# A change to a kernel

A Trainium2 kernel in Tile. Each change is traced through the code before it is run; then its result is given, and at the end why.

## The inputs

From the reference program:

~~~python
D_MODEL = 1024
BATCH = 1
SEQ = 256
DEPTH = 2
CHUNK = 64
D_POOL = D_MODEL // 4
POOL_WINDOWS = (2, 4, 8, 16)
N_POOL_GROUPS = len(POOL_WINDOWS)
POOL_GROUP = D_POOL // N_POOL_GROUPS
D_GMLP = 3 * D_MODEL // 8
GMLP_HEADS = 4
GMLP_HEAD_DIM = D_GMLP // GMLP_HEADS
GMLP_BLOCK = 128
D_CONV = D_MODEL - D_POOL - D_GMLP
CONV_WIDTH = 31
D_MIX = D_POOL + D_GMLP + D_CONV
D_IN = D_POOL + 2 * D_GMLP + 2 * D_CONV
D_FF = 2816
N_EXPERTS = 8
TOP_K = 2
D_FF_EXPERT = 3584
N_DENSE = (DEPTH + 1) // 2
N_MOE = DEPTH // 2
EPS = 1e-6
kernel_name = "hybrid_pool_gmlp_conv_moe_trunk"
_drawn_inputs = setup_inputs
def setup_inputs(seed: int = 0) -> dict:
    key = jax.random.key(seed)
    k = jax.random.split(key, 26)
    f32 = jnp.float32
    nrm = lambda kk, shape, s: jax.random.normal(kk, shape, f32) * s
    return {
        "x": nrm(k[0], (BATCH, SEQ, D_MODEL), 1.0),
        "norm1_g": 1.0 + nrm(k[1], (DEPTH, D_MODEL), 0.05),
        "w_in": nrm(k[2], (DEPTH, D_MODEL, D_IN), D_MODEL ** -0.5),
        "pool_w": nrm(k[3], (DEPTH, N_POOL_GROUPS, POOL_GROUP, POOL_GROUP), POOL_GROUP ** -0.5),
        "pool_scale": 1.0 + nrm(k[4], (DEPTH, D_POOL), 0.1),
        "gm_norm_g": 1.0 + nrm(k[5], (DEPTH, D_GMLP), 0.05),
        "gm_ws": nrm(k[6], (DEPTH, GMLP_HEADS, GMLP_BLOCK, GMLP_BLOCK), 0.5 * GMLP_BLOCK ** -0.5),
        "gm_b": 1.0 + nrm(k[7], (DEPTH, GMLP_HEADS, GMLP_BLOCK), 0.1),
        "conv_dw_w": nrm(k[8], (DEPTH, CONV_WIDTH, D_CONV), CONV_WIDTH ** -0.5),
        "conv_dw_b": nrm(k[9], (DEPTH, D_CONV), 0.02),
        "conv_ln_g": 1.0 + nrm(k[10], (DEPTH, D_CONV), 0.05),
        "conv_ln_b": nrm(k[11], (DEPTH, D_CONV), 0.02),
        "conv_pw_w": nrm(k[12], (DEPTH, D_CONV, D_CONV), D_CONV ** -0.5),
        "conv_pw_b": nrm(k[13], (DEPTH, D_CONV), 0.02),
        "w_out": nrm(k[14], (DEPTH, D_MIX, D_MODEL), D_MIX ** -0.5),
        "norm2_g": 1.0 + nrm(k[15], (DEPTH, D_MODEL), 0.05),
        "ffn_wg": nrm(k[16], (N_DENSE, D_MODEL, D_FF), D_MODEL ** -0.5),
        "ffn_wu": nrm(k[17], (N_DENSE, D_MODEL, D_FF), D_MODEL ** -0.5),
        "ffn_wd": nrm(k[18], (N_DENSE, D_FF, D_MODEL), D_FF ** -0.5),
        "moe_router": nrm(k[19], (N_MOE, D_MODEL, N_EXPERTS), D_MODEL ** -0.5),
        "moe_wg": nrm(k[20], (N_MOE, N_EXPERTS, D_MODEL, D_FF_EXPERT), D_MODEL ** -0.5),
        "moe_wu": nrm(k[21], (N_MOE, N_EXPERTS, D_MODEL, D_FF_EXPERT), D_MODEL ** -0.5),
        "moe_wd": nrm(k[22], (N_MOE, N_EXPERTS, D_FF_EXPERT, D_MODEL), D_FF_EXPERT ** -0.5),
        "final_g": 1.0 + nrm(k[23], (D_MODEL,), 0.05),
    }
def setup_inputs(seed=0):
    import zlib
    import numpy as np
    out = dict(_drawn_inputs(seed))
    spreads = {}
    factors = {}
    for name, (base, spread) in spreads.items():
        noise = np.random.default_rng([zlib.crc32(name.encode()), seed]).standard_normal(out[name].shape)
        drawn = base * np.exp(spread * noise) if base else spread * noise
        out[name] = __import__('jax').numpy.asarray(drawn.astype(out[name].dtype))
    for name, factor in factors.items():
        out[name] = (out[name] * factor).astype(out[name].dtype)
    return out
~~~

## The kernel

This version passes the check below. Parts that the changes do not touch are left out, as marked.

~~~python
from collections import deque
from contextlib import ExitStack
import numpy as np
import concourse.bass as bass
import concourse.tile as tile
from concourse import mybir
from concourse._compat import with_exitstack
F32 = mybir.dt.float32
F32R = mybir.dt.float32r
I32 = mybir.dt.int32
AF = mybir.ActivationFunctionType
ALU = mybir.AluOpType
AX = mybir.AxisListType
P = 128
D = 1024
S = 256
NT = 2
DEPTH = 2
KD = D // P
DC = 384
NCT = DC // P
HEADS = 4
HD = DC // HEADS
CW = 31
DPOOL = 256
DFF = 2816
NFC = DFF // 256
E = 8
DFE = 3584
NEC = DFE // 512
EPS = 1e-6
QW = 1024
WINDOWS = (2, 4, 8, 16)
HALO = 16
GROUPS = (("c0", 256), ("c1", 256), ("c2", 256), ("a", DPOOL), ("v", DC), ("u", DC))
LOOKAHEAD = 4
RAW = 2048
# ... lines 38 to 43 stand in the diff
FILL = [(11, 0), (4, 0), (1, 0), (21, 0), (0, 0), (0, 0), (18, 7), (0, 13), (0, 3), (11, 13), (1, 0), (0, 0), (0, 0), (0, 0), (3, 0), (6, 0), (99, 99)]
PC_DW = 0
PC_DWB = PC_DW + NCT * CW
PC_LNG = PC_DWB + NCT
PC_LNB = PC_LNG + NCT
PC_PWB = PC_LNB + NCT
PC_PS = PC_PWB + NCT
PC_GMB = PC_PS + 2
PC_N = PC_GMB + HEADS
CC_ID = 0
CC_TRI = CC_ID + P
CC_IOTA = CC_TRI + P
CC_LT = CC_IOTA + P
CC_N = CC_LT + E * E
CM_F = 0
CM_H = CM_F + 4 * P
CM_P = CM_H + 4 * HALO
CM_N = CM_P + 4 * HALO
class Stream:
    def __init__(self, load, split, chunks, slots):
        self.load, self.split = load, split
        self.pieces, self.units = [], []
        for ap, sizes, *more in chunks:
            whole = bool(more and more[0])
            per = more[1] if len(more) > 1 else max(1, RAW // max(sizes))
            at = 0
            for j in range(0, len(sizes), per):
                group = sizes[j:j + per]
                off = 0
                for n in group:
                    self.units.append((len(self.pieces), off, n, off + n == sum(group), whole))
                    off += n
                b, at0 = (ap, at) if len(ap.shape) == 2 else (ap[at // RAW], at % RAW)
                self.pieces.append(b[:, at0:at0 + off])
                at += off
        self.tiles, self.parts, self.slots = {}, {}, deque(slots)
        self.loaded = self.cut = self.used = self.freed = 0
    def mark(self):
        return dict(self.tiles), dict(self.parts), deque(self.slots), self.loaded, self.cut, self.used, self.freed
    def back(self, mark):
        tiles, parts, slots, self.loaded, self.cut, self.used, self.freed = mark
        self.tiles, self.parts, self.slots = dict(tiles), dict(parts), deque(slots)
    def loads(self, upto=None):
        while self.slots and self.loaded < min(len(self.pieces) if upto is None else upto, len(self.pieces)):
            self.tiles[self.loaded] = self.slots.popleft()
            self.load(self.tiles[self.loaded], self.pieces[self.loaded])
            self.loaded += 1
    def release(self, i):
        self.slots.append(self.tiles.pop(i))
        self.loads()
    def pump(self, ahead=LOOKAHEAD, pool=False):
        while self.cut < min(self.freed + ahead, len(self.units)):
            i, off, n, last, whole = self.units[self.cut]
            src = self.tiles[i][:, off:off + n]
            self.parts[self.cut] = src if whole else self.split(src, n, pool)
            self.cut += 1
            if last and not whole:
                self.release(i)
    def get(self):
        self.used += 1
        return self.parts.pop(self.used - 1)
    def done(self, pool=False):
        i, _, _, last, whole = self.units[self.freed]
        self.freed += 1
        if last and whole:
            self.release(i)
        self.pump(pool=pool)
@with_exitstack
def trunk_kernel(ctx, tc, x_in, w_in, w_out, ffn_gu, ffn_d, moe_g, moe_u, moe_d, router,
                 params, gains, gm_gain, gm_wsT, pool_w, conv_pw, consts, pool_m, out):
    nc = tc.nc
    PS = bass.MemoryType.PSUM
    con = ctx.enter_context(tc.tile_pool(name="con", bufs=1))
    raw = ctx.enter_context(tc.tile_pool(name="raw", bufs=1))
    spl = ctx.enter_context(tc.tile_pool(name="spl", bufs=LOOKAHEAD))
    acc = ctx.enter_context(tc.tile_pool(name="acc", bufs=4, space=PS))
    gup = ctx.enter_context(tc.tile_pool(name="gup", bufs=2, space=PS))
    tpp = ctx.enter_context(tc.tile_pool(name="tpp", bufs=2, space=PS))
    wk = ctx.enter_context(tc.tile_pool(name="wk", bufs=2))
    hp = ctx.enter_context(tc.tile_pool(name="hp", bufs=1))
    ctx.enter_context(tc.manual_schedule())
    V, A, G, T = nc.vector, nc.scalar, nc.gpsimd, nc.tensor
    ring = [raw.tile([P, RAW], F32, name="wraw%d" % i) for i in range(NRAW)]
    def load(w, src):
        nc.sync.dma_start(out=w[:, :src.shape[1]], in_=src)
    def split(src, n, pool):
        hi = spl.tile([P, QW], F32R, tag="whi", name="whi")
        lo = spl.tile([P, QW], F32R, tag="wlo", name="wlo")
        A.activation(hi[:, :n], src, AF.Copy)
        (G if pool else V).tensor_tensor(out=lo[:, :n], in0=src, in1=hi[:, :n], op=ALU.subtract)
        return hi, lo
    chunks = []
    for l in range(DEPTH):
        col = 0
        for _, width in GROUPS:
            n = QW // width * width
            chunks.append((w_in[l][:, col * KD:(col + width) * KD], [n] * (width * KD // n), False,
                           RAW // n if l or col > 256 else 1))
            col += width
        for i in range(2):
            chunks.append((w_out[l, i], [QW] * 4, i == 0))
        if l == 0:
            for c in range(NFC + 1):
                if c < NFC:
                    chunks.append((ffn_gu[c], [QW] * 4))
                if c:
# ... lines 150 to 163 stand in the diff
    A.dma_start(out=cst[:], in_=consts)
    ident = cst[:, CC_ID:CC_ID + P]
    tri = cst[:, CC_TRI:CC_TRI + P]
    iota1 = cst[:, CC_IOTA:CC_IOTA + P]
    x = con.tile([P, NT, D], F32, name="x")
    def load_x(t):
        for hf in range(2):
            nc.sync.dma_start(out=x[:, t, hf * 512:(hf + 1) * 512],
                              in_=x_in[t * P:(t + 1) * P, hf * 512:(hf + 1) * 512])
    par = con.tile([P, DEPTH, PC_N], F32, name="par")
    mh = con.tile([P, 1], F32, name="mh")
    V.memset(mh[:], -0.5)
    one = con.tile([P, 1], F32, name="one")
    V.memset(one[:], 1.0)
    ones = one[:].broadcast_to([P, P])
    rt = con.tile([P, KD, E], F32, name="rt")
    sel = con.tile([P, NT, E], F32, name="sel")
    gate = con.tile([P, NT, E], F32, name="gate")
    pos = con.tile([P, NT, E], F32, name="pos")
    def split_x(ps, hi, lo):
        A.activation(hi, ps, AF.Copy)
        V.tensor_tensor(out=lo, in0=ps, in1=hi, op=ALU.subtract)
    def mm3(ps, xh, xl, wh, wl, start, stop):
        T.matmul(ps, xh, wh, start=start, stop=False)
        T.matmul(ps, xh, wl, start=False, stop=False)
        T.matmul(ps, xl, wh, start=False, stop=stop)
    def mm_unit(ps, xh, xl, w, k0, n, width, last=KD, started=False):
        for kk in range(n):
            sl = slice(kk * width, (kk + 1) * width)
            k = k0 + kk
            mm3(ps, xh[:, k, :], xl[:, k, :], w[0][:, sl], w[1][:, sl],
                k == 0 and not started, k == last - 1)
    def rsqrt(dst, src, scalar1, op0):
        V.tensor_scalar(out=dst, in0=src, scalar1=scalar1, scalar2=EPS, op0=op0, op1=ALU.add)
        G.tensor_tensor(out=dst, in0=dst, in1=mh[:], op=ALU.pow)
    def gain(i):
        g = wk.tile([P, D], F32, tag="gain", name="gain", bufs=2)
        nc.sync.dma_start(out=g[:], in_=gains[i:i + 1, :].broadcast_to([P, D]))
        return g
    def transposes(src, n):
        ps = tpp.tile([P, 4, P], F32, tag="tp", name="tps")
        for j in range(n):
            T.transpose(ps[:, j, :], src[:, j * P:(j + 1) * P], ident)
        return ps
    def rms_start(t, hold=None):
        hs = hold[0][t] if hold else [wk.tile([P, 512], F32, tag="h", name="h", bufs=3) for _ in range(2)]
        return hs, wk.tile([P, 2], F32, tag="ss", name="ss"), hold and hold[1]
    def rms_half(t, hf, state, add=None):
        hs, ss, g = state
        sl = slice(hf * 512, (hf + 1) * 512)
        xs = x[:, t, sl]
        if add is not None:
            V.tensor_tensor(out=xs, in0=add[:], in1=xs, op=ALU.add)
        if g:
            V.tensor_tensor(out=hs[hf][:], in0=xs, in1=g[:, sl], op=ALU.mult)
        A.activation(add[:] if g else hs[hf][:], xs, AF.Square, scale=1.0 / 32.0, accum_out=ss[:, hf:hf + 1])
    def rms_root(state):
        ss = state[1]
        rsqrt(ss[:, 0:1], ss[:, 0:1], ss[:, 1:2], ALU.add)
    def rms_end(t, g, state):
        hs, ss, left = state
        if left:
            return hs, ss
        for hf in range(2):
            sl = slice(hf * 512, (hf + 1) * 512)
            V.scalar_tensor_tensor(out=hs[hf][:], in0=x[:, t, sl], scalar=ss[:, 0:1], in1=g[:, sl],
                                   op0=ALU.mult, op1=ALU.mult)
        return hs
    def rms(t, g, add=None, hold=None):
        state = rms_start(t, hold)
        for hf in range(2):
            rms_half(t, hf, state, add and add[hf])
        rms_root(state)
        return rms_end(t, g, state)
    def across(name, t, shape=(KD, P), dtype=F32R):
        return hp.tile([P, *shape], dtype, tag="%s%d" % (name, t), name=name)
    def flipper():
        hh, hl = [None] * NT, [None] * NT
        def put(t, hs):
            hh[t], hl[t] = across("hh", t), across("hl", t)
            for q in range(2):
                ps = transposes(hs[q], 4)
                split_x(ps[:], hh[t][:, 4 * q:4 * q + 4, :], hl[t][:, 4 * q:4 * q + 4, :])
        return hh, hl, put
# ... lines 248 to 265 left out
    def mixing(l, mx, hh, hl, second):
        pool = mx.pool
        tmp = lambda name: wk.tile([P, 512], F32, tag="h", name=name, bufs=3)
        small = lambda name: pool.tile([P, S], F32, tag="th", name=name, bufs=3)
        cb = pool.tile([P, NCT, CW - 1 + S], F32, name="cb")
        mix_f = pool.tile([P, NT, 4, P], F32, name="mixf")
        banks = [gup.tile([P, 2, S], F32, tag="gu", name="ps_conv") for _ in range(2)]
        sums = [banks[c % 2][:, c // 2, :] for c in range(NCT)]
        part = pool.tile([P, S], F32, name="part")
        waiting, side = [], []
        plan = iter(FILL)
        def fill():
            n, m = next(plan)
# ... lines 279 to 281 left out
            while n and any(q for _, q in waiting):
                c, q = max(((c, q) for c, q in waiting if q), key=lambda w: (w[0] % 2 != fill.last, len(w[1])))
                fill.last = c % 2
                q.pop(0)()
                n -= 1
        fill.last = None
        turn = [0]
        def done():
            W.done(pool=POOLED[min(turn[0], len(POOLED) - 1)] == "p")
            turn[0] += 1
# ... lines 292 to 309 left out
        def conv(c, n=0):
            rest = [lambda k=k: tap(c, k, n) for k in range(n, CW)]
            side.extend(lambda k=k: tap(c, k, n) for k in range(n))
            if n:
                side.append(lambda: waiting.append((c, rest)))
            else:
                waiting.append((c, rest))
# ... lines 317 to 329 left out
        pc = [acc.tile([P, 512], F32, tag="acc", name="ps_c") for _ in range(2)]
        us = [W.get() for _ in range(4)]
# ... lines 332 to 344 left out
        ps = acc.tile([P, 512], F32, tag="acc", name="ps_c")
        us = [W.get() for _ in range(2)]
# ... lines 347 to 358 left out
        pa = acc.tile([P, 512], F32, tag="acc", name="ps_a")
        us = [W.get() for _ in range(2)]
# ... lines 361 to 371 left out
        pv = [acc.tile([P, 512], F32, tag="acc", name="ps_v") for _ in range(NT)]
# ... lines 373 to 387 left out
        for t in range(NT):
            v = tmp("vn")[:, :DC]
            ss = pool.tile([P, 1], F32, tag="ssv", name="ssv", bufs=2)
# ... lines 391 to 394 left out
        pu = [acc.tile([P, 512], F32, tag="acc", name="ps_u") for _ in range(NT)]
        pz = [None] * NT
        for q in range(4):
# ... lines 398 to 401 left out
            if q == 0:
                fill()
                for t in range(NT):
                    v, ss = vn[t]
# ... lines 406 to 410 left out
                    pz[t] = acc.tile([P, 512], F32, tag="acc", name="ps_z")
# ... lines 412 to 423 left out
        po = [[acc.tile([P, 512], F32, tag="acc", name="ps_o") for _ in range(2)] for _ in range(NT)]
# ... lines 425 to 449 left out
        us = [W.get() for _ in range(4)]
# ... lines 451 to 454 left out
        ps = tpp.tile([P, 4, P], F32, tag="tp", name="ps_ct")
# ... lines 456 to 458 left out
    def conv_b(ps, mx, tmp):
        st = mx.pool.tile([P, 6], F32, tag="st", name="st", bufs=2)
        mv = mx.pool.tile([P, 2], F32, tag="mv", name="mv", bufs=2)
        pf = ps[:, :NCT, :].rearrange("p c s -> p (c s)")
        V.bn_stats(st[:], pf)
        V.bn_aggr(mv[:], st[:])
        V.tensor_scalar(out=mv[:, 1:2], in0=mv[:, 1:2], scalar1=EPS, scalar2=None, op0=ALU.add)
        G.tensor_tensor(out=mv[:, 1:2], in0=mv[:, 1:2], in1=mh[:], op=ALU.pow)
        xn = tmp("xn")[:, :DC]
        V.tensor_scalar(out=xn, in0=pf, scalar1=mv[:, 0:1], scalar2=mv[:, 1:2],
                        op0=ALU.subtract, op1=ALU.mult)
        return xn
    def conv_c(l, xn, tmp):
        ps = transposes(xn, NCT)
# ... lines 473 to 478 left out
        ps = tpp.tile([P, 4, P], F32, tag="tp", name="pps")
# ... lines 480 to 488 left out
    def pool_a(t, aS, cm, small):
        ps = tpp.tile([P, 512], F32, tag="tp", name="ps_m")
        for g in range(4):
            r, f = 64 * (g % 2), (g // 2) * P
            a = aS[t][:, g * 64:(g + 1) * 64]
            full, first, prev = (cm[:, m + g * n:m + (g + 1) * n]
# ... lines 495 to 504 left out
    def pool_b(l, t, dT, pbd, mix_f):
        ps = tpp.tile([P, 512], F32, tag="tp", name="ps_b")
        for c in range(2):
            T.matmul(ps[:, c * P:(c + 1) * P], pbd[:, c, :], dT[:, c * P:(c + 1) * P], start=True, stop=True)
        for c in range(2):
            sc = par[:, l, PC_PS + c:PC_PS + c + 1]
            A.activation(mix_f[:, t, c, :], ps[:, c * P:(c + 1) * P], AF.Copy, scale=sc)
    def ffn(ff, hh, hl, second, g_next):
        y = []
        def swish(gu):
            s = ff.tile([P, 256], F32, tag="silu", name="silu", bufs=4)
            A.activation(s[:], gu[:, :256], AF.Silu)
            V.tensor_tensor(out=s[:], in0=s[:], in1=gu[:, 256:], op=ALU.mult)
            return s
        def flip_act(s):
            ah = ff.tile([P, 2, P], F32R, tag="ah", name="ah", bufs=4)
            al = ff.tile([P, 2, P], F32R, tag="al", name="al", bufs=4)
            ps = transposes(s, 2)
            split_x(ps[:, :2, :], ah[:], al[:])
            return ah, al
        def down(c, t, j, a, u):
            for hf in range(2):
                sl = slice(hf * 512, (hf + 1) * 512)
                mm3(y[t][hf][:], a[0][:, j, :], a[1][:, j, :], u[0][:, sl], u[1][:, sl],
                    c == 0 and j == 0, c == NFC - 1 and j == 1)
        act = None
        for c in range(NFC):
            if c:
                gu = [gup.tile([P, 512], F32, tag="gu", name="ps_gu") for _ in range(NT)]
            else:
                gu = [acc.tile([P, 512], F32, tag="acc", name="ps_gu0") for _ in range(NT)]
            held = c in (0, NFC - 1)
            us = []
            for q in range(4):
                us.append(W.get())
                for t in range(1 if held else NT):
                    if c == 0 and q == 3:
                        second()
                    mm_unit(gu[t][:], hh[t], hl[t], us[q], 2 * q, 2, 512)
                if not held:
                    W.done()
                if c == 1 and q == 1:
                    act = [flip_act(s[t]) for t in range(NT)]
            if held:
                s0 = swish(gu[0])
                for q in range(4):
                    mm_unit(gu[1][:], hh[1], hl[1], us[q], 2 * q, 2, 512)
                    W.done()
                s = [s0, swish(gu[1])]
            else:
                s = [swish(gu[t]) for t in range(NT)]
            if c == 0:
                y += [[acc.tile([P, 512], F32, tag="acc", name="ffn_y") for _ in range(2)] for _ in range(NT)]
            if c == NFC - 1:
                break
            if act:
                for j in range(2):
                    u = W.get()
                    for t in range(NT):
                        down(c - 1, t, j, act[t], u)
                    W.done()
            if c:
                act = [flip_act(s[t]) for t in range(NT)]
        last = [flip_act(s[0])]
        us = [W.get() for _ in range(4)]
        def products(t, i):
            if i == 2 and t == 0:
                last.append(flip_act(s[1]))
            down(NFC - 2 + i // 2, t, i % 2, (act if i < 2 else last)[t], us[i])
        return products, y
    def boundary(products, ps, g, put, early, hold=None):
# ... lines 576 to 579 left out
        for i in range(4):
# ... lines 581 to 583 left out
            if i < 2:
                W.done(pool=i == 1)
            if early and i == 2:
                state = rms_start(1, hold)
                rms_half(1, 0, state, ps[1][0])
        if not early:
            state = rms_start(1, hold)
            rms_half(1, 0, state, ps[1][0])
        rms_half(1, 1, state, ps[1][1])
        rms_root(state)
        W.done()
        hs1 = rms_end(1, g, state)
        W.done()
        return hs0, hs1
    lt = cst[:, CC_LT:CC_LT + E * E].rearrange("p (a b) -> p a b", a=E)
    def logits(t, hh, hl, rts):
        ps = acc.tile([P, 512], F32, tag="acc", name="ps_r")
        for k in range(KD):
            T.matmul(ps[:, :2 * E], hh[t][:, k, :], rts[:, k, :], start=(k == 0), stop=False)
            T.matmul(ps[:, :2 * E], hl[t][:, k, :], rts[:, k, :], start=False, stop=(k == KD - 1))
        return ps
    def choose(t, ps, ss, mo):
        L = mo.tile([P, E], F32, tag="L", name="L", bufs=2)
        A.activation(L[:], ps[:, E:2 * E], AF.Copy)
        V.tensor_tensor(out=L[:], in0=ps[:, :E], in1=L[:], op=ALU.add)
        V.tensor_scalar(out=L[:], in0=L[:], scalar1=ss, scalar2=None, op0=ALU.mult)
        La = L[:].unsqueeze(2).broadcast_to([P, E, E])
        Lb = L[:].unsqueeze(1).broadcast_to([P, E, E])
        gt = mo.tile([P, E, E], F32, tag="gt", name="gt")
        eq = mo.tile([P, E, E], F32, tag="eq", name="eq")
        V.tensor_tensor(out=eq[:], in0=Lb, in1=La, op=ALU.is_equal)
        V.tensor_tensor(out=gt[:], in0=Lb, in1=La, op=ALU.is_gt)
        V.tensor_tensor(out=eq[:], in0=eq[:], in1=lt, op=ALU.mult)
        V.tensor_tensor(out=gt[:], in0=gt[:], in1=eq[:], op=ALU.add)
        rank = mo.tile([P, E], F32, tag="rank", name="rank", bufs=2)
        V.tensor_reduce(out=rank[:], in_=gt[:], axis=AX.X, op=ALU.add)
        V.tensor_scalar(out=sel[:, t, :], in0=rank[:], scalar1=2.0, scalar2=None, op0=ALU.is_lt)
        return L
    def places(t):
        ps = acc.tile([P, 512], F32, tag="acc", name="ps_p")
        T.matmul(ps[:, :E], tri, sel[:, t, :], start=True, stop=(t == 0))
        if t:
            T.matmul(ps[:, :E], ones, sel[:, 0, :], start=False, stop=True)
        V.scalar_tensor_tensor(out=pos[:, t, :], in0=ps[:, :E], scalar=1.0, in1=sel[:, t, :],
                               op0=ALU.add, op1=ALU.mult)
    def weigh_a(t, L, sv, vs):
        V.tensor_tensor(out=sv[:], in0=sel[:, t, :], in1=L[:], op=ALU.mult)
        V.tensor_reduce(out=vs[:], in_=sv[:], axis=AX.X, op=ALU.add)
        V.tensor_scalar(out=vs[:], in0=vs[:], scalar1=-0.5, scalar2=None, op0=ALU.mult)
    def weigh_b(t, L, sv, vs):
        A.activation(sv[:], L[:], AF.Tanh, bias=vs[:])
    def weigh_c(t, sv):
        V.tensor_scalar(out=sv[:], in0=sv[:], scalar1=0.5, scalar2=0.5, op0=ALU.mult, op1=ALU.add)
        V.tensor_tensor(out=gate[:, t, :], in0=sv[:], in1=sel[:, t, :], op=ALU.mult)
    def count(mo):
        ps = acc.tile([P, 512], F32, tag="acc", name="ps_n")
# ... lines 640 to 648 stand in the diff
        V.tensor_copy(mosti[:], most[:])
# ... lines 650 to 827 stand in the diff
                nc.sync.dma_start(out=out[t * P:(t + 1) * P, hf * 512:(hf + 1) * 512], in_=h[:])
    load_x(0)
    W.loads(1)
    g = gain(0)
    W.loads(2)
    load_x(1)
    mix_ctx = tc.tile_pool(name="mx0", bufs=1)
    mx = Mix()
    mx.pool = mix_ctx.__enter__()
    W.loads(4)
    small_loads(0, mx, 0)
    W.loads(6)
    small_loads(0, mx, 1)
    W.loads(NRAW)
    hh, hl, put = flipper()
    hs0 = rms(0, g)
    W.pump(1, pool=True)
    put(0, hs0)
    W.pump(2)
    state = rms_start(1)
    for hf in range(2):
        rms_half(1, hf, state)
    rms_root(state)
    W.pump(3)
    hs1 = rms_end(1, g, state)
    W.pump()
    gf = gain(DEPTH)
    products, ps = mixing(0, mx, hh, hl, lambda: put(1, hs1))
    hh, hl, put = flipper()
    hs0, hs1 = boundary(products, ps, gf, put, True)
    mix_ctx.__exit__(None, None, None)
    with tc.tile_pool(name="ff", bufs=2) as ff:
        g = gain(1)
        products, ps = ffn(ff, hh, hl, lambda: put(1, hs1), g)
        nc.sync.dma_start(out=rt[:], in_=router)
        hh, hl, put = flipper()
        hs0, hs1 = boundary(products, ps, g, put, False)
    mix_ctx = tc.tile_pool(name="mx1", bufs=1)
    mx = Mix()
    mx.pool = mix_ctx.__enter__()
    small_loads(1, mx, 0)
    small_loads(1, mx, 1)
    gf = gain(DEPTH + 1)
    products, ps = mixing(1, mx, hh, hl, lambda: put(1, hs1))
    mix_ctx.__exit__(None, None, None)
    mo = ctx.enter_context(tc.tile_pool(name="mo", bufs=1))
    tok = mo.tile([P, NT, D], F32, name="tok")
    hold = [[tok[:, t, hf * 512:(hf + 1) * 512] for hf in range(2)] for t in range(NT)], gf
    rts = mo.tile([P, KD, 2 * E], F32R, name="rts")
    split_x(rt[:], rts[:, :, :E], rts[:, :, E:])
    Ls, counts = [None] * NT, []
# ... lines 879 to 885 stand in the diff
        def scale(t):
            for h in hs[t]:
# ... lines 888 to 894 stand in the diff
        s = []
        for t in range(NT):
            ps = gup.tile([P, 512], F32, tag="gu", name="ps_gu0")
            for q in range(4):
                mm_unit(ps[:], hh[t], hl[t], us[q], 2 * q, 2, 512)
                if (t, q) in between:
                    f, *args = between[t, q]
                    f(*args)
                if t:
                    W.done(pool=q in (1, 2))
            s.append(wk.tile([P, 512], F32, tag="h", name="s", bufs=3))
            A.activation(s[t][:], ps[:], AF.Silu, scale=ss[t])
        return s
    def weighing():
        sv = [(mo.tile([P, E], F32, name="sv%d" % t), mo.tile([P, 1], F32, name="vs%d" % t)) for t in range(NT)]
        return [lambda: [weigh_a(t, Ls[t], *sv[t]) for t in range(NT)],
                lambda: [weigh_b(t, Ls[t], *sv[t]) for t in range(NT)],
                lambda: [weigh_c(t, sv[t][0]) for t in range(NT)]]
# ... lines 913 to 924 stand in the diff
def _blocks(w):
    *outer, p, n = w.shape
    return np.moveaxis(w.reshape(*outer, p, n // RAW, RAW), -2, -3)
def _consts():
    c = np.zeros((P, CC_N), np.float32)
    i = np.arange(P)
    c[:, CC_ID:CC_ID + P] = np.eye(P)
    c[:, CC_TRI:CC_TRI + P] = i[:, None] < i[None, :]
    c[:, CC_IOTA:CC_IOTA + P] = i[None, :] + 1
    a = np.arange(E)
    c[:, CC_LT:CC_LT + E * E] = (a[None, :] < a[:, None]).reshape(-1)
    return c
def _pool_matrices():
    c = np.zeros((P, CM_N), np.float32)
    i = np.arange(P)
    d = i[None, :] - i[:, None]
    for g, w in enumerate(WINDOWS):
# ... lines 942 to 948 left out
def _layout(i):
# ... lines 950 to 952 left out
    splits = np.split(a["w_in"], [DPOOL, DPOOL + DC, DPOOL + 2 * DC, DPOOL + 3 * DC], axis=2)
    parts = dict(zip(("a", "u", "v", "cv", "cg"), splits))
    for c in range(NCT):
        parts["c%d" % c] = np.concatenate([parts[n][:, :, c * P:(c + 1) * P] for n in ("cv", "cg")], axis=2)
    o["w_in"] = np.stack([np.concatenate(
        [_kxn(parts[n][l], KD).reshape(P, -1) for n, _ in GROUPS], axis=1) for l in range(DEPTH)])
    o["w_out"] = a["w_out"].reshape(DEPTH, KD, P, 2, 512).transpose(0, 2, 1, 3, 4)
    first = o["w_out"][:, :, :4].reshape(DEPTH, P, 2, 2, 2, 512).transpose(0, 1, 2, 4, 3, 5).reshape(DEPTH, P, -1)
    last = o["w_out"][:, :, 4:].transpose(0, 1, 3, 2, 4).reshape(DEPTH, P, -1)
    o["w_out"] = np.stack([_blocks(first), _blocks(last)], axis=1)
    g = a["ffn_wg"][0].reshape(KD, P, NFC, 1, 256)
    u = a["ffn_wu"][0].reshape(KD, P, NFC, 1, 256)
# ... lines 965 to 967 left out
    for n in ("moe_wg", "moe_wu"):
        o[n] = _blocks(a[n][0].reshape(E, KD, P, NEC, 512).transpose(0, 3, 2, 1, 4).reshape(E, NEC, P, 4096))
    o["moe_wd"] = _blocks(a["moe_wd"][0].reshape(E, NEC, 4, P, D).transpose(0, 1, 3, 2, 4).reshape(E, NEC, P, 4096))
    o["router"] = _kxn(a["moe_router"][0], KD)
    par = np.zeros((P, DEPTH, PC_N), np.float32)
    for l in range(DEPTH):
        par[:, l, PC_DW:PC_DWB] = a["conv_dw_w"][l].reshape(CW, NCT, P).transpose(2, 1, 0).reshape(P, -1)
        for n, c in (("conv_dw_b", PC_DWB), ("conv_ln_g", PC_LNG), ("conv_ln_b", PC_LNB), ("conv_pw_b", PC_PWB)):
            par[:, l, c:c + NCT] = a[n][l].reshape(NCT, P).T
        par[:, l, PC_PS:PC_PS + 2] = a["pool_scale"][l].reshape(2, P).T
        par[:, l, PC_GMB:PC_GMB + HEADS] = a["gm_b"][l].T
# ... lines 979 to 987 left out
def kernel(**inputs):
# ... lines 989 to 992 left out
    for name, a in _layout(inputs).items():
        arrays[f"in_{name}_dram"] = a
        args.append(nc.dram_tensor(f"in_{name}_dram", a.shape, mybir.dt.from_np(a.dtype), kind="ExternalInput").ap())
    args.append(nc.dram_tensor("out_0_dram", (S, D), F32, kind="ExternalOutput").ap())
# ... lines 997 to 1000 left out
~~~

## The check

Each version is built for the chip and then run in the instruction-level simulator with its race detector on. The run must end, and the outputs must be finite and agree with the reference within bounds. A version can fail by a data race, a semaphore race, a deadlock, NaN or inf, wrong values, a read of memory that it has not written, or a refusal by the build. The simulator fills memory that was never written with NaN and refuses most reads of bytes that still belong to an earlier tile. Tile gives a tile its slot at its first write; tiles of one tag take their slots in the order in which the code first writes them, while other ready work may be reordered; a deadlock over slots is found when the kernel is built.

## Change 1, to the kernel above

~~~diff
--- before.py
+++ after.py
@@ -38,6 +38,7 @@
 NRAW = 14
 HALF = 64
 QUARTER = 32
+CAP = HALF + QUARTER
 POOLED = 'vvvppppppvppvvvvppvvpp'
 ZQ = 3
 NSIDE = 12
@@ -150,14 +151,15 @@
                     chunks.append((ffn_d[c - 1], [QW] * 2))
     def expert_chunks(opening):
         ch = []
-        for e in range(E):
-            for c in range(NEC + 1):
-                end = e == E - 1 and c >= NEC - 1
-                per = 1 if end else 2
-                if c < NEC:
-                    ch += [(w[e, c], [QW] * 4, bool(e + c) or w is moe_u or not opening, per) for w in (moe_g, moe_u)]
-                if c:
-                    ch.append((moe_d[e, c - 1], [QW] * 3 + [512] * 2 if end and c == NEC else [QW] * 4, True, per))
+        last = E * NEC
+        for i in range(last + 1):
+            per = 1 if i >= last - 1 else 2
+            if i < last:
+                ch += [(w[i // NEC, i % NEC], [QW] * 4, bool(i) or w is moe_u or not opening, per)
+                       for w in (moe_g, moe_u)]
+            if i:
+                ch.append((moe_d[(i - 1) // NEC, (i - 1) % NEC], [QW] * 3 + [512] * 2 if i == last else [QW] * 4,
+                           True, per))
         return ch
     W = Stream(load, split, chunks + expert_chunks(True), ring)
     cst = con.tile([P, CC_N], F32, name="cst")
@@ -640,9 +642,7 @@
         for t in range(NT):
             T.matmul(ps[:, :E], ones, sel[:, t, :], start=(t == 0), stop=(t == NT - 1))
         many = mo.tile([P, E], I32, name="many")
-        over = mo.tile([P, E], F32, name="over")
-        V.tensor_scalar(out=over[:], in0=ps[:, :E], scalar1=HALF + QUARTER + 0.5, scalar2=None, op0=ALU.is_gt)
-        V.scalar_tensor_tensor(out=many[:], in0=ps[:, :E], scalar=HALF + 0.5, in1=over[:], op0=ALU.is_gt, op1=ALU.add)
+        V.tensor_scalar(out=many[:], in0=ps[:, :E], scalar1=HALF + 0.5, scalar2=None, op0=ALU.is_gt)
         most = mo.tile([P, 1], F32, name="most")
         V.tensor_reduce(out=most[:], in_=ps[:, :E], axis=AX.X, op=ALU.max)
         mosti = mo.tile([P, 1], I32, name="mosti")
@@ -650,178 +650,189 @@
         return many, mosti
     class Room:
         def __init__(self, mo):
-            self.mo = mo
             self.Sg = [mo.tile([P, NT, P], F32, name="Sg%d" % i) for i in range(2)]
-            self.ST = [mo.tile([P, NT, P], F32, name="ST%d" % i) for i in range(2)]
-            self.s = mo.tile([P, 512], F32, name="silu2")
-            self.ah = [mo.tile([P, 4, P], F32, name="eah%d" % i) for i in range(2)]
-            self.hx = mo.tile([P, 512], F32, name="hx")
-            self.xs = None
+            self.ST = [mo.tile([P, NT, P], F32R, name="ST%d" % i) for i in range(2)]
+            self.s = mo.tile([P, 3, P], F32, name="silu2")
+            self.ah = [mo.tile([P, 3, P], F32, name="eah%d" % i) for i in range(2)]
+            self.yl = mo.tile([P, 512], F32R, name="yl")
+            self.ys = None
         def take(self):
-            if self.xs is None:
+            if self.ys is None:
                 self.xs = [across("hh", i, dtype=F32) for i in range(2)]
-                self.ys = [across("hl", i, (512,), F32) for i in range(2)]
+                hl = [across("hl", i, (2, 512), F32) for i in range(2)]
+                self.ys = [h[:, 0, :] for h in hl]
+                self.hx = [h[:, 1, :] for h in hl] + [self.xs[0][:, q:q + 4, :].rearrange("p a b -> p (a b)") for q in (0, 4)]
                 for y in self.ys:
-                    V.memset(y[:], 0.0)
+                    V.memset(y, 0.0)
                 self.tp = [tpp.tile([P, 4, P], F32, tag="tp", name="ps_tp") for _ in range(2)]
                 self.gu = [gup.tile([P, 512], F32, tag="gu", name="ps_gu") for _ in range(2)]
-                self.y = [[acc.tile([P, 512], F32, tag="acc", name="ps_ye") for _ in range(2)] for _ in range(2)]
-    ENGINES = ((mybir.EngineType.PE, T), (mybir.EngineType.Activation, A), (mybir.EngineType.DVE, V),
-               (mybir.EngineType.SP, nc.sync))
+                self.gx, self.ux, self.y, self.yx = (acc.tile([P, 512], F32, tag="acc", name=name)
+                                                     for name in ("ps_gx", "ps_ux", "ps_y", "ps_yx"))
+                for b in (self.gx, self.ux, self.yx):
+                    V.memset(b[:, :256], 0.0)
     def experts(room, tok, W, gf, weighing=(), opening=None, counts=None):
         weighing = list(weighing)
         index = {}
         def reach(e):
-            if counts and e < E:
-                index[e] = {k: eng.value_load(counts[0][0:1, e:e + 1], min_val=0, max_val=2) for k, eng in ENGINES}
-        def places_of(e):
-            Sg = room.Sg[e % 2]
+            if counts:
+                index[e] = T.value_load(counts[0][0:1, e:e + 1])
+        def extra(e, do):
+            if counts:
+                with tc.If(index[e] > 0):
+                    do()
+            else:
+                do()
+        def gather(e):
+            Sg, ST = room.Sg[e % 2], room.ST[e % 2]
             for t in range(NT):
                 V.tensor_scalar(out=Sg[:, t, :], in0=iota1, scalar1=pos[:, t, e:e + 1],
                                 scalar2=None, op0=ALU.is_equal)
-        def gather(e, q):
-            Sg, xs, ps = room.Sg[e % 2], room.xs[e % 2], room.tp[1 - q]
-            for kk in range(4):
-                k = 4 * q + kk
-                for t in range(NT):
-                    T.matmul(ps[:, kk, :], tok[:, t, k * P:(k + 1) * P], Sg[:, t, :],
-                             start=(t == 0), stop=(t == NT - 1))
-            A.activation(xs[:, 4 * q:4 * q + 2, :], ps[:, :2, :], AF.Copy)
-            V.tensor_copy(xs[:, 4 * q + 2:4 * q + 4, :], ps[:, 2:, :])
-        def back(e):
-            ps = room.tp[1]
+            yield
+            xs = room.xs[e % 2]
+            for q in range(2):
+                ps = room.tp[q]
+                for kk in range(4):
+                    k = 4 * q + kk
+                    for t in range(NT):
+                        T.matmul(ps[:, kk, :], tok[:, t, k * P:(k + 1) * P], Sg[:, t, :],
+                                 start=(t == 0), stop=(t == NT - 1))
+                A.activation(xs[:, 4 * q:4 * q + 2, :], ps[:, :2, :], AF.Copy)
+                V.tensor_copy(xs[:, 4 * q + 2:4 * q + 4, :], ps[:, 2:, :])
+                yield
+            ps = room.tp[0]
             for t in range(NT):
-                T.transpose(ps[:, t, :], room.Sg[e % 2][:, t, :], ident)
-            A.activation(room.ST[e % 2][:], ps[:, :NT, :], AF.Copy)
-        def slots(part):
-            return slice(0, HALF) if part == 0 else slice(HALF + QUARTER * (part - 1), HALF + QUARTER * part)
-        def shape(part):
-            return (HALF, 256, 0) if part == 0 else (QUARTER, P, 256 + P * (part - 1))
-        def groups(ps, left, right, part, start, stop):
-            n, m, at = shape(part)
-            for r in range(P // n):
-                T.matmul(ps[n * r:n * (r + 1), at:at + m], left, right[:, m * r:m * (r + 1)],
-                         start=start and part == 0, stop=stop, skip_group_check=True)
-        def up(e, ps, parts, between=None):
+                T.transpose(ps[:, t, :], Sg[:, t, :], ident)
+            A.activation(ST[:], ps[:, :NT, :], AF.Copy)
+            reach(e)
+            yield
+        def wide(ps, at, left, right, start, stop):
+            for r in range(2):
+                T.matmul(ps[HALF * r:HALF * (r + 1), at:at + 256], left, right[:, 256 * r:256 * (r + 1)],
+                         start=start, stop=stop, skip_group_check=True)
+        def slim(ps, at, left, right, start, stop):
+            for r in range(4):
+                T.matmul(ps[QUARTER * r:QUARTER * (r + 1), at:at + P], left, right[:, P * r:P * (r + 1)],
+                         start=start, stop=stop, skip_group_check=True)
+        def up(e, us, ps, form, at):
             xs = room.xs[e % 2]
-            us = [W.get() for _ in range(4)]
-            for part in range(parts):
-                for k in range(KD):
-                    groups(ps, xs[:, k, slots(part)], us[k // 2][:, k % 2 * 512:(k % 2 + 1) * 512], part,
-                           k == 0, k == KD - 1)
-                    if part == parts - 1 and k % 2:
-                        W.done()
-                if between and part == 0:
-                    between()
-        def turned(ah, part, j):
-            return ah[:, j % 2, HALF * (j // 2):HALF * (j // 2 + 1)] if part == 0 else \
-                ah[:, part + 1, QUARTER * j:QUARTER * (j + 1)]
-        def down(c, ah, y, parts):
-            us = [W.get() for _ in range(4)]
-            for part in range(parts):
-                for j in range(4):
-                    for hf in range(2):
-                        groups(y[hf], turned(ah, part, j), us[j][:, hf * 512:(hf + 1) * 512], part,
-                               c == 0 and j == 0, False)
-                    if part == parts - 1:
-                        W.done()
-        def down_last(e, ah, y, parts):
-            end = e == E - 1
-            us = [W.get() for _ in range(4)]
-            for hf in range(2):
-                if hf and end:
-                    W.done()
-                    W.pump(2)
-                    us[3] = W.get()
-                for part in range(parts):
+            for k in range(KD):
+                form(ps, 0, xs[:, k, at], us[k // 2][:, k % 2 * 512:(k % 2 + 1) * 512], k == 0, k == KD - 1)
+        FIRST, LAST = slice(0, HALF), slice(HALF, HALF + QUARTER)
+        def silu(c):
+            s = room.s
+            A.activation(s[:, :2, :].rearrange("p a b -> p (a b)"), room.gu[0][:, :256], AF.Silu)
+            A.activation(s[:, 2, :], room.gx[:, :P], AF.Silu)
+        def times():
+            s = room.s
+            s0 = s[:, :2, :].rearrange("p a b -> p (a b)")
+            V.tensor_tensor(out=s0, in0=s0, in1=room.gu[1][:, :256], op=ALU.mult)
+            V.tensor_tensor(out=s[:, 2, :], in0=s[:, 2, :], in1=room.ux[:, :P], op=ALU.mult)
+        def turn(ah):
+            tp = room.tp[1]
+            for j in range(3):
+                T.transpose(tp[:, j, :], room.s[:, j, :], ident)
+            A.activation(ah[:, :1, :], tp[:, :1, :], AF.Copy)
+            V.tensor_copy(ah[:, 1:, :], tp[:, 1:3, :])
+        def down_first(c, ah, j, hf, w, stop):
+            wide(room.y, 256 * hf, ah[:, j % 2, HALF * (j // 2):HALF * (j // 2 + 1)], w,
+                 c + j + hf == 0, stop)
+        def down_last(c, ah, j, hf, w, stop):
+            slim(room.yx, P * hf, ah[:, 2, QUARTER * j:QUARTER * (j + 1)], w, c + j + hf == 0, stop)
+        def down(e, c, ah, us):
+            for part in range(2):
+                def do():
                     for j in range(4):
-                        w = us[j][:, hf * 512:(hf + 1) * 512] if j < 3 or not end else us[3][:]
-                        groups(y[hf], turned(ah, part, j), w, part, False, j == 3)
-                for part in range(parts):
-                    n, m, at = shape(part)
-                    for r in range(P // n):
-                        o, i = room.ys[hf][slots(part), m * r:m * (r + 1)], y[hf][n * r:n * (r + 1), at:at + m]
-                        if r % 2:
-                            A.activation(o, i, AF.Copy)
-                        else:
-                            V.tensor_copy(o, i)
-            for _ in range(4):
-                W.done()
-        def combine(e, hf, after=None):
+                        for hf in range(2):
+                            (down_last if part else down_first)(c, ah, j, hf, us[j][:, hf * 512:(hf + 1) * 512],
+                                                                c == NEC - 1 and j == 3)
+                extra(e, do) if part else do()
+        def cut_y(hf):
+            ys = room.ys[hf]
+            for slots, n, m, ps, at in ((FIRST, HALF, 256, room.y, 256 * hf), (LAST, QUARTER, P, room.yx, P * hf)):
+                for r in range(P // n):
+                    o, i = ys[slots, m * r:m * (r + 1)], ps[n * r:n * (r + 1), at:at + m]
+                    if r % 2:
+                        A.activation(o, i, AF.Copy)
+                    else:
+                        V.tensor_copy(o, i)
+            yh = wk.tile([P, 512], F32R, tag="h", name="yh", bufs=3)
+            yl = room.yl if hf else wk.tile([P, 512], F32R, tag="h", name="yl", bufs=3)
+            split_x(ys, yh[:], yl[:])
+            return yh, yl
+        def combine(e, hf, yh, yl, after=None):
             for t in range(NT):
                 ps = room.tp[t]
                 pf = ps[:].rearrange("p a b -> p (a b)")
-                T.matmul(pf, room.ST[e % 2][:, t, :], room.ys[hf][:], start=True, stop=True)
+                T.matmul(pf, room.ST[e % 2][:, t, :], yh[:], start=True, stop=False)
+                T.matmul(pf, room.ST[e % 2][:, t, :], yl[:], start=False, stop=True)
                 xs = x[:, t, hf * 512:(hf + 1) * 512]
                 V.scalar_tensor_tensor(out=xs, in0=pf, scalar=gate[:, t, e:e + 1], in1=xs,
                                        op0=ALU.mult, op1=ALU.add)
                 if after:
                     after(t, hf, ps)
-        def expert(e, parts, opened):
-            wide, y, s = 256 + P * (parts - 1), room.y[e % 2], room.s
-            turns = {}
-            def turn(c):
-                tp, ah = room.tp[c % 2], room.ah[c % 2]
-                for j in range(parts + 1):
-                    T.transpose(tp[:, j, :], s[:, j * P:(j + 1) * P], ident)
-                A.activation(ah[:, :1, :], tp[:, :1, :], AF.Copy)
-                V.tensor_copy(ah[:, 1:parts + 1, :], tp[:, 1:parts + 1, :])
+        coming = gather(0)
+        opened = opening(coming) if opening else None
+        room.take()
+        list(coming)
+        pend, late = None, 0
+        for e in range(E):
+            coming = gather(e + 1) if e + 1 < E else iter(())
             for c in range(NEC):
                 for i in range(2):
-                    if opened and c + i == 0:
+                    if opened and e + c + i == 0:
+                        for t in range(NT):
+                            wide(room.gu[0], 0, room.Sg[0][:, t, FIRST], opened[t], t == 0, t == NT - 1)
+                        for t in range(NT):
+                            slim(room.gx, 0, room.Sg[0][:, t, LAST], opened[t], t == 0, t == NT - 1)
+                        A.activation(room.s[:, :2, :].rearrange("p a b -> p (a b)"), room.gu[0][:, :256], AF.Copy)
+                        A.activation(room.s[:, 2, :], room.gx[:, :P], AF.Copy)
                         continue
-                    up(e, room.gu[i], parts, (lambda: turn(0)) if (c, i) == (1, 0) else None)
+                    us = [W.get() for _ in range(4)]
+                    up(e, us, room.gu[i], wide, FIRST)
+                    extra(e, lambda: up(e, us, (room.gx, room.ux)[i], slim, LAST))
+                    for _ in range(4):
+                        W.done()
                     if i == 0:
-                        A.activation(s[:, :wide], room.gu[0][:, :wide], AF.Silu)
-                V.tensor_tensor(out=s[:, :wide], in0=s[:, :wide], in1=room.gu[1][:, :wide], op=ALU.mult)
-                if c:
-                    down(c - 1, room.ah[(c - 1) % 2], y, parts)
-                    turn(c)
-                if c == 4 and e + 1 < E:
-                    places_of(e + 1)
+                        if c == 1 and e + c == 1:
+                            turn(room.ah[0])
+                        silu(c)
+                        if c == 1 and e:
+                            for hf in range(2):
+                                combine(e - 1, hf, *late[hf])
+                times()
+                if pend:
+                    us = [W.get() for _ in range(4)]
+                    down(*pend, us)
+                    for _ in range(4):
+                        W.done()
+                    if pend[1] == NEC - 1:
+                        late = [cut_y(hf) for hf in range(2)]
+                    turn(room.ah[c % 2])
+                if c > 1:
+                    next(coming, None)
                 if e == 0 and 1 < c < 2 + len(weighing):
                     weighing[c - 2]()
-            if e + 1 < E:
-                gather(e + 1, 0)
-            down_last(e, room.ah[(NEC - 1) % 2], y, parts)
-        def first():
-            places_of(0)
-        if opening:
-            opened = opening(first)
-        room.take()
-        if not opening:
-            first()
-        gather(0, 0)
-        reach(0)
-        reach(1)
-        gather(0, 1)
-        back(0)
-        if opening:
-            for part in range(3):
-                for t in range(NT):
-                    groups(room.gu[0], room.Sg[0][:, t, slots(part)], opened[t], part, t == 0, t == NT - 1)
-            A.activation(room.s[:], room.gu[0][:], AF.Copy)
-        for e in range(E):
-            if counts:
-                mark = W.mark()
-                for arm in tc.Switch(index[e], 3, hint="expert%d" % e if e else None):
-                    W.back(mark)
-                    expert(e, arm + 1, opening and e == 0)
-            else:
-                expert(e, 3, False)
-            if e + 1 < E:
-                if counts:
-                    tc.switch_hint(index[e + 1], 3, "expert%d" % (e + 1))
-                gather(e + 1, 1)
-                back(e + 1)
-                reach(e + 2)
-                for hf in range(2):
-                    combine(e, hf)
-        ss = [wk.tile([P, 2], F32, tag="ss", name="ss") for _ in range(NT)]
-        flat = [t[:].rearrange("p a b -> p (a b)") for t in room.ah]
-        states = [((room.s, room.hx), ss[0], None), ((flat[0], flat[1]), ss[1], None)]
+                pend = (e, c, room.ah[c % 2])
+        e, c, ah = pend
+        W.pump(5)
+        us = [W.get() for _ in range(3)]
+        for part, form in enumerate((down_first, down_last)):
+            def do():
+                for j in range(3):
+                    for hf in range(2):
+                        form(c, ah, j, hf, us[j][:, hf * 512:(hf + 1) * 512], False)
+            extra(e, do) if part else do()
+        late = []
         for hf in range(2):
-            combine(E - 1, hf, lambda t, hf, ps: rms_half(t, hf, states[t]))
+            u = W.get()
+            down_first(c, ah, 3, hf, u, True)
+            extra(e, lambda: down_last(c, ah, 3, hf, u, True))
+            late.append(cut_y(hf))
+        for _ in range(5):
+            W.done()
+        states = [(room.hx[2 * t:2 * t + 2], wk.tile([P, 2], F32, tag="ss", name="ss"), None) for t in range(NT)]
+        for hf in range(2):
+            combine(e, hf, *late[hf], lambda t, hf, ps: rms_half(t, hf, states[t]))
         for t in range(NT):
             rms_root(states[t])
             for hf, h in enumerate(rms_end(t, gf, states[t])):
@@ -879,7 +890,7 @@
     hh, hl, put = flipper()
     (hs0, ss0), (hs1, ss1) = boundary(products, ps, gf, lambda t, hs: put(t, hs[0]), True, hold=hold)
     gf = gain(2 * DEPTH)
-    def opening(first):
+    def opening(coming):
         hs, ss = (hs0, hs1), (ss0[:, 0:1], ss1[:, 0:1])
         def route(t):
             Ls[t] = choose(t, logits(t, hh, hl, rts), ss[t], mo)
@@ -888,7 +899,7 @@
                 A.activation(h[:], h[:], AF.Copy, scale=ss[t])
         def counted():
             counts.extend(count(mo))
-            first()
+            next(coming)
         between = {(0, 0): (put, 1, hs1), (0, 1): (scale, 0), (0, 2): (route, 0), (0, 3): (route, 1),
                    (1, 0): (scale, 1), (1, 1): (places, 0), (1, 2): (places, 1), (1, 3): (counted,)}
         us = [W.get() for _ in range(4)]
@@ -913,12 +924,13 @@
     room = Room(mo)
     experts(room, tok, W, gf, weighing(), opening, counts)
     over = nc.values_load(counts[1][0:1, 0:1], min_val=0, max_val=S)
-    with tc.If(over > P):
-        V.tensor_scalar(out=pos[:], in0=pos[:], scalar1=-float(P), scalar2=None, op0=ALU.add)
-        W2 = Stream(load, split, expert_chunks(False), W.slots)
-        W2.loads()
-        W2.pump()
-        experts(room, tok, W2, gf)
+    for least in (CAP, 2 * CAP):
+        with tc.If(over > least):
+            V.tensor_scalar(out=pos[:], in0=pos[:], scalar1=-float(CAP), scalar2=None, op0=ALU.add)
+            W2 = Stream(load, split, expert_chunks(False), ring)
+            W2.loads()
+            W2.pump()
+            experts(room, tok, W2, gf)
 def _kxn(w, kt):
     k, n = w.shape
     return w.reshape(kt, P, n).transpose(1, 0, 2)
~~~

### Trace

1. Hunks in order.
   - `CAP = 96` is new.
   - `expert_chunks` runs one index i over 57 steps.
   - `count` gives 0/1 in `many` and drops `over`.
   - `Room` changes: `ST` is F32R, `s` and `ah` have 3 blocks, `yl` is new, `ys`/`hx` are views of the `hl`/`hh` tags, and the four `acc` banks become gx, ux, y, yx.
   - `experts` replaces the Switch by PE-only `tc.If` blocks, a gather generator, a one-chunk-late `down`, and a late `combine`.
   - `opening` takes `coming`.
   - The overflow runs for 96 and for 192, on `ring`.

2. Weight order. Stream step i holds gate(i), up(i), down(i-1).
   - First trip: `opening` takes four split units of gate 0. The `continue` takes none, then i=1 takes up 0. `pend` is None, so no down is taken.
   - Trip 1: gate 1, up 1, down 0.
   - Trip 7 (e=1, c=0): gate 7, up 7, then down of (0,6), which is `moe_d[6 // 7, 6 % 7]`.
   - Last: i=56 gives 3 units of 1024 and 2 of 512, total 4096. The tail gets 3, then one per hf. The fourth row's halves match j=3.

3. Are units cut before `get`? Each group starts with used == freed, and `done` pumps to freed+4, so four gets are covered. The tail calls `W.pump(5)`. Steps 55 and 56 use one-unit pieces: 4+4+4+5 = 17 against 14 slots. After 12 are freed only 5 remain, all loaded. Five `W.done()` follow. Every get, split and release stands outside `extra`, so Python state does not depend on the branch.

4. Generator. `gather` yields after Sg, q=0, q=1 and ST/reach. In `opening`, `next(coming)` follows `counts.extend`, and it touches only Sg, pos, written by `places`, and the constant `iota1`. `take()` precedes `list(coming)`, which uses `room.xs` and `room.tp`. For e+1 the nexts fall at c=2,3,4,5,6, so `reach(e+1)` is called at c=5. `index[e]` exists before the first `extra(e, ...)`, and `index[e-1]` survives in the dictionary for the late down.

5. Double buffers. `combine(e-1)` is issued at c=1 with ST[(e-1)%2], while `gather(e+1)` writes that ST at c=5. Could ah collide at the seam? c=6 uses ah[0], and so does c=0 of the next expert. `down(*pend, us)` reads ah[0] before `turn(room.ah[c % 2])` writes it, and Tile tracks that WAR. At e=0, c=1 the `turn(room.ah[0])` comes before `silu(c)`, so chunk 0 in `s` is kept.

6. Accumulation bits. In y the first product (c=0, j=0, hf=0) has start. At r=0 it clears quadrants 0-1, at r=1 quadrants 2-3, whole bank. hf=1 then writes columns 256..511 with start False onto clear bits and overwrites. The Trainium skill's PSUM page allows exactly this: one first_mm, later groups in disjoint columns. yx follows the same rule with four quadrants and columns 0..127 and 128..255. Does the clear hit an uncut result? `cut_y` for e-1 is issued at (e, c=0), and the first down of e at (e, c=1). Closed. In gx/ux each r owns its quadrant, with start at k=0.

7. Layouts. gu has slot at 64r+s and feature 256r+m. Transposed block j' holds 256r+128j'+p, so j=2r+j' and `ah[:, j % 2, HALF * (j // 2):...]` is right. gx has 32r+s and 128r+m, giving `ah[:, 2, QUARTER * j:...]`. `cut_y` puts y[64r.., 256hf..] into ys[0:64, 256r..] and yx[32r.., 128hf..] into ys[64:96, 128r..]. Output starts 0, 32, 64, 96 are quadrant starts.

8. Branch not taken (count at most 64). `silu` reads gx[:, :128], `times` reads ux[:, :128], and `cut_y` reads yx[:, :256]. The memset covers `b[:, :256]` of these three banks, so no byte is unwritten. Later they hold a former expert's finite values. Do those leak? No token has pos in 65..96, so those ST rows are zero and the products vanish. y is written in full by the wide form.

9. Slots 97..128. Sg compares against all 128 of iota, so an overflowing expert has ones there. `up` reads xs only to 96. ys rows 96..127 are zeroed by `V.memset(y, 0.0)` and never written, since `cut_y` ends at row 96. yh and yl are zero there. With over > 96, pos loses 96, and again with over > 192; three passes reach 288, above S=256. Unselected tokens have pos 0 or below and match nothing.

10. Tile slots. Tag "h" has 3: opened s[0], s[1] end at e=0, c=0. `cut_y` then takes yh0, yl0, yh1, with `room.yl` for the fourth. The next three come after `combine` at c=1, so there is no cycle. "acc" has 4: the logits, places and count tiles end inside `opening`, then gx, ux, yx and y are written. "gu" has 2 and "tp" 2. hl: (2, 512) F32 is 4096 B, equal to KD*P*4. Room goes from 12288 B to 10752 B.

11. Final norm. `hx` is hl rows 1 for t=0 and xs[0] for t=1; expert 7 used xs[1] and, in this pass, nobody else writes xs[0] after expert 6's gather. The third state entry None sends the square into hs, then `rms_end` rewrites it and the DMA reads it.

12. Operands. ST, yh, yl are all F32R and written as such by `A.activation`/`V.tensor_tensor`. Both operands of wide/slim are F32. ST holds 0/1 and yh+yl carries y. GpSimd gets no PSUM operand, and no VectorE instruction has two PSUM inputs.

13. Conditional sync. The If bodies hold only matmuls, and the condition is loaded only on T. Does a reader such as `silu` wait for the block? Tile tracks gx through the block, and the If is scheduled as one unit. Whether `tc.If` accepts a value held by one engine, and `value_load` without bounds, is not shown in the printed lines; the Trainium skill does not say.

14. Second pass. W ends with all 14 slots released, so handing out `ring` reuses tiles whose last readers Tile knows. `take` is skipped, `counts` is None, so every `extra` runs directly; gate and tok are still intact. The second W2 starts after the first has released everything.

15. Weighing. No fault followed from the traced lines. The riskiest new access is the read of gx, ux and yx when the PE block is skipped, closed by `V.memset(b[:, :256], 0.0)` together with the zero ST rows. What remains is the builder's view of a one-engine If, so a pass is expected.

Verdict before the run: it passes the check (chance of passing: 82 in 100).

### Result

The version passed the check. It also gave the right result on a Trainium2 chip.

## Why change 1 passed

A near version deadlocked:

~~~text
DeadlockException: Deadlock detected!
Tile yl_4715 (needed by I-4717, InstTensorTensor from kernel.py::187) is waiting for a slot of tag 'h' of pool 'wk' (bufs=3); all of that tag's slots are held by yh_4704, yh_4714, yl_4705.
If the tiles on a line above must be live at the same time, raise bufs= for their tag or give some of them another tag.
  line 1008, in kernel: with tile.TileContext(nc) as tc:
~~~

From that version to this one:

~~~diff
--- before.py
+++ after.py
@@ -655,4 +655,5 @@
             self.s = mo.tile([P, 3, P], F32, name="silu2")
             self.ah = [mo.tile([P, 3, P], F32, name="eah%d" % i) for i in range(2)]
+            self.yl = mo.tile([P, 512], F32R, name="yl")
             self.ys = None
         def take(self):
@@ -756,5 +757,5 @@
                         V.tensor_copy(o, i)
             yh = wk.tile([P, 512], F32R, tag="h", name="yh", bufs=3)
-            yl = wk.tile([P, 512], F32R, tag="h", name="yl", bufs=3)
+            yl = room.yl if hf else wk.tile([P, 512], F32R, tag="h", name="yl", bufs=3)
             split_x(ys, yh[:], yl[:])
             return yh, yl
~~~

The place where it could most easily break is tag "h" of pool `wk`, with `bufs=3`. `late = [cut_y(hf) for hf in range(2)]` makes a high and a low part for each half, and all four stay live until `combine(e - 1, hf, *late[hf])` runs at `c == 1` of the next expert, or at the tail after both cuts.

In the near version all four came from tag "h". Its message names the holders `yh_4704`, `yh_4714` and `yl_4705`, and the waiter `yl_4715`, first written by the subtraction in `split_x`. The holders are released only by matmuls that the code writes after that subtraction; the first `combine` reads both parts of half 0, but it is issued after both cuts.

Here `yl = room.yl if hf else wk.tile(...)` puts the fourth tile in its own `mo` buffer, so three tiles meet three slots. Reuse of the single `room.yl` for the next expert is ordered as an ordinary write after read, since the earlier `combine` is issued first.

The rule comes from the stated behaviour of Tile slots and the message: tiles of one tag that are live together may not exceed its `bufs`.

The trace in hindsight. Step 10 decided it: it counts three tag "h" tiles and sends the fourth to `room.yl`. No statement of the trace proved false. Step 3, "Every get, split and release stands outside `extra`" holds: the tail has `extra(e, lambda: down_last(c, ah, 3, hf, u, True))` with `u = W.get()` outside. Its "5 remain, all loaded" holds too: 17 one-unit pieces meet 14 slots, and the releases load the rest. Step 9, "Unselected tokens have pos 0 or below and match nothing" holds, as iota starts at 1. Step 10, "Room goes from 12288 B to 10752 B" holds: the old buffers sum to 12288 B per partition and the new to 10752 B. The pass settles step 13's doubts on the one-engine If.

To carry over. When a change keeps result tiles live longer before their readers, count the tiles of each tag that are live together, against its `bufs`, each up to its last access in issue order.
